# A change to a kernel

A Trainium2 kernel in raw Bass for eight cores. Each change is traced through the code before it is run; then its result is given, and at the end why.

## The inputs

From the reference program:

~~~python
D_MODEL = 1024
BATCH = 8
SEQ = 2048
DEPTH = 1
DEC_BATCH = 128
DEC_SEQ = 1
PAST_LEN = 16384
PAGE_SIZE = 128
PLE_DIM = 256
MIX_WIDTH = D_MODEL
GLA_HEADS = 4
GLA_WIDTH = MIX_WIDTH // 2
GLA_DV = GLA_WIDTH // GLA_HEADS
GLA_DK = GLA_DV // 2
GLA_RANK = 16
GLA_GATE_NORM = 16.0
GLA_CHUNK = 64
CONV_WIDTH = MIX_WIDTH - GLA_WIDTH
CONV_GROUPS = 8
CONV_K = 3
D_FF = ((8 * D_MODEL // 3 + 127) // 128) * 128
EPS = 1e-6
N_NORMS = 8
SPLIT_SIZES = (GLA_HEADS * GLA_DK, GLA_HEADS * GLA_DK, GLA_WIDTH, GLA_WIDTH, GLA_RANK, CONV_WIDTH, CONV_WIDTH, CONV_WIDTH)
IN_COLS = sum(SPLIT_SIZES)
kernel_name = "hymba_gla_shortconv_macaron_decoder_step"
def setup_inputs(seed: int = 0) -> dict:
    key = jax.random.key(seed)
    ks = jax.random.split(key, 24)
    nrm = lambda k, shape, scale: jax.random.normal(k, shape, jnp.float32) * scale
    D = D_MODEL
    return {
        "x_prompt": nrm(ks[0], (BATCH, SEQ, D), 1.0),
        "x_sample": nrm(ks[1], (DEC_BATCH, DEC_SEQ, D), 1.0),
        "state_gla": nrm(ks[2], (DEPTH, DEC_BATCH, GLA_HEADS, GLA_DK, GLA_DV), 1.0),
        "state_conv": nrm(ks[3], (DEPTH, DEC_BATCH, CONV_K - 1, CONV_WIDTH), 1.0),
        "p_prompt": nrm(ks[4], (DEPTH, BATCH, SEQ, PLE_DIM), 1.0),
        "p_sample": nrm(ks[5], (DEPTH, DEC_BATCH, DEC_SEQ, PLE_DIM), 1.0),
        "norm_g": 1.0 + nrm(ks[6], (DEPTH, N_NORMS, D), 0.05),
        "w_in": nrm(ks[7], (DEPTH, D, IN_COLS), D ** -0.5),
        "w_gate_up": nrm(ks[8], (DEPTH, GLA_RANK, GLA_HEADS * GLA_DK), GLA_RANK ** -0.5),
        "b_gate": nrm(ks[9], (DEPTH, GLA_HEADS * GLA_DK), 0.1),
        "gla_norm_g": 1.0 + nrm(ks[10], (DEPTH, GLA_DV), 0.05),
        "conv_w": nrm(ks[11], (DEPTH, CONV_K, CONV_WIDTH), CONV_K ** -0.5),
        "w_out": nrm(ks[12], (DEPTH, MIX_WIDTH, D), MIX_WIDTH ** -0.5),
        "ffn1_gate": nrm(ks[13], (DEPTH, D, D_FF), D ** -0.5),
        "ffn1_up": nrm(ks[14], (DEPTH, D, D_FF), D ** -0.5),
        "ffn1_down": nrm(ks[15], (DEPTH, D_FF, D), D_FF ** -0.5),
        "ffn2_gate": nrm(ks[16], (DEPTH, D, D_FF), D ** -0.5),
        "ffn2_up": nrm(ks[17], (DEPTH, D, D_FF), D ** -0.5),
        "ffn2_down": nrm(ks[18], (DEPTH, D_FF, D), D_FF ** -0.5),
        "w_ple_proj": nrm(ks[19], (DEPTH, PLE_DIM, D), PLE_DIM ** -0.5),
        "w_ple_gate": nrm(ks[20], (DEPTH, D, D), D ** -0.5),
    }
~~~

## The kernel

This version passes the check below. Parts that the changes do not touch are left out, as marked.

~~~python
import contextlib
import numpy as np
import concourse.bass as bass
import concourse.mybir as mybir
from concourse.bass_utils import run_bass_kernel_spmd
F32 = mybir.dt.float32
F32R = mybir.dt.float32r
AF = mybir.ActivationFunctionType
ALU = mybir.AluOpType
NCORES = 8
D = 1024
SEQ = 2048
NS = 16
DFF = 2816
NJ = DFF // 128
# ... lines 16 to 18 left out
TILES = [344] * 6
AHEAD = 6.0
RUN = 20.0
URGE = 2.0
# ... lines 23 to 28 stand in the diff
C_W = 392
C_OD, C_OV, C_UN, C_LN, C_NI = 0, 128, 256, 384, 512
CR_W = 640
class Ref:
# ... lines 33 to 35 left out
class Buf:
    def __init__(self, name, t, P, W):
        self.name, self.t, self.P, self.W = name, t, P, W
    def v(self, lo, hi, p0=0, p1=None, r=False, a=None, sl=None):
        p1 = self.P if p1 is None else p1
        ap = self.t[p0:p1, lo:hi]
        if r:
            ap = ap.bitcast(F32R)
        if a is not None:
            ap = ap.rearrange("p (a b) -> p a b", a=a)
            if sl is not None:
                ap = ap[:, :, sl[0]:sl[1]]
        return Ref(self.name, lo, hi, ap)
class Op:
    __slots__ = ("eng", "fn", "reads", "writes", "kw", "before", "after", "prio", "due")
    def __init__(self, eng, fn, reads, writes, kw, prio):
        self.eng, self.fn, self.reads, self.writes, self.kw, self.prio = eng, fn, reads, writes, kw, prio
        self.before, self.after, self.due = set(), [], None
class Prog:
    def __init__(self, nc, stack):
        self.nc, self.stack = nc, stack
        self.streams = {e: [] for e in ("pe", "act", "dve", "pool", "sp")}
# ... lines 58 to 60 left out
        self.known = {e: {} for e in self.streams}
        self.recs = {}
        self.out_tokens = []
        self.psum_names = set()
        self.done = {}
        self.free = {e: 0.0 for e in self.streams}
        self.link = 0.0
# ... lines 68 to 73 stand in the diff
    def psum(self, name):
        t = self.stack.enter_context(self.nc.psum_tensor("ps_" + name, [128, 512], F32))
        self.psum_names.add(name)
        return Buf(name, t, 128, 512)
    def _deps_read(self, r, deps, eng):
        ps = r.base in self.psum_names
        for rec in self.recs.get(r.base, []):
            if ps or (rec[0] < r.hi and r.lo < rec[1]):
                if rec[2] is not None:
                    deps.add(rec[2])
                if ps:
                    for k_, v_ in rec[3].items():
                        if not (k_[0] == "e" and k_[1] == eng):
                            deps.add((k_[0], k_[1], v_))
    def _deps_write(self, w, deps):
        ps = w.base in self.psum_names
        for rec in self.recs.get(w.base, []):
            if ps or (rec[0] < w.hi and w.lo < rec[1]):
                if rec[2] is not None:
# ... lines 93 to 95 left out
    def _split(self, base, lo, hi):
        out = []
        for rec in self.recs.setdefault(base, []):
            cuts = [rec[0]] + [x for x in (lo, hi) if rec[0] < x < rec[1]] + [rec[1]]
            for p, q in zip(cuts[:-1], cuts[1:]):
                out.append([p, q, rec[2], dict(rec[3])])
        self.recs[base] = out
        return out
    def _reg_read(self, r, tok):
        k_ = (tok[0], tok[1])
        at = r.lo
        for rec in sorted(self._split(r.base, r.lo, r.hi), key=lambda x: x[0]):
            if rec[0] < r.hi and r.lo < rec[1]:
                rec[3][k_] = max(rec[3].get(k_, 0), tok[2])
                if rec[0] > at:
                    self.recs[r.base].append([at, rec[0], None, {k_: tok[2]}])
                at = max(at, rec[1])
        if at < r.hi:
            self.recs[r.base].append([at, r.hi, None, {k_: tok[2]}])
    def _reg_write(self, w, tok):
        lst = [rec for rec in self._split(w.base, w.lo, w.hi) if not (w.lo <= rec[0] and rec[1] <= w.hi)]
        lst.append([w.lo, w.hi, tok, {}])
        self.recs[w.base] = lst
    def ready(self, eng, reads, writes):
        deps = set()
        for r in reads:
            self._deps_read(r, deps, eng)
        for w in writes:
            self._deps_write(w, deps)
        return max([self.done.get(d, 0.0) for d in deps if not (d[0] == "e" and d[1] == eng == "pe")] + [0.0]) + 0.1
# ... lines 126 to 135 left out
    def blocked(self, reads, writes):
        return any(self.clash(reads, writes, o) for o in self.pending)
    def op(self, eng, fn, reads=(), writes=(), **kw):
        reads, writes = list(reads), list(writes)
        if eng in ("pe", "pool"):
            self.settle([o for o in self.pending if self.clash(reads, writes, o)])
            return self.emit_op(eng, fn, reads, writes, **kw)
        new = Op(eng, fn, reads, writes, kw, self.prio)
        for o in self.pending:
            if self.clash(reads, writes, o):
                new.before.add(o)
                o.after.append(new)
        self.pending.append(new)
# ... lines 149 to 153 left out
    def emit_pending(self, o):
# ... lines 155 to 157 left out
        self.emit_op(o.eng, o.fn, o.reads, o.writes, **o.kw)
    def pick(self):
        best = None
        for o in self.pending:
            if o.before:
                continue
            if o.due is None:
                o.due = self.ready(o.eng, o.reads, o.writes)
            t = max(o.due, self.free[o.eng])
            tab = o.kw.get("table")
            turn = SWITCH if tab is not None and tab != self.table else 0.0
            key = (t + turn if o.due > self.free[o.eng] + 0.15 else self.free[o.eng], o.due - o.prio + turn)
            if best is None or key < best[0]:
# ... lines 171 to 176 stand in the diff
        for w in writes:
            self._deps_write(w, deps)
        if dma is None:
            self.seq[eng] += 1
            tok = ("e", eng, self.seq[eng])
# ... lines 182 to 187 left out
        start = max([self.free[eng]] + [self.done.get(d, 0.0) + 0.1 for d in deps if not (d[0] == "e" and d[1] == eng == "pe")])
        width = writes[0].hi - writes[0].lo if writes else 512
        if dma is None:
            if dur is None:
                dur = 0.19 + 0.00094 * min(width, 1376)
            if table is not None and table != self.table:
                dur += 1.28
                self.table = table
            self.free[eng] = start + dur
            self.done[tok] = start + dur
        else:
            self.free[eng] = start + (0.53 if eng == "pool" else 0.06)
            if eng == "pool":
# ... lines 201 to 205 left out
        for d in deps:
            key = (d[0], d[1])
            if d[0] == "e" and d[1] == eng and eng == "pe":
                continue
            if self.known[eng].get(key, 0) >= d[2]:
                continue
            need[key] = max(need.get(key, 0), d[2])
        for key, val in need.items():
            self.known[eng][key] = val
        self.streams[eng].append((sorted(need.items()), fn, tok, ndma))
# ... lines 216 to 219 left out
        if is_output:
            self.out_tokens.append(tok)
        return tok
    def finish_waits(self, eng="sp"):
        need = {}
        for d in self.out_tokens:
            key = (d[0], d[1])
            need[key] = max(need.get(key, 0), d[2])
        self.streams[eng].append((sorted(need.items()), None, None, 0))
    def emit(self, block):
# ... lines 230 to 232 left out
        def run(engname, e):
            for waits, fn, tok, ndma in prog.streams[engname]:
                for key, val in waits:
                    e.wait_ge(sem(key), val)
                if fn is None:
                    continue
                res = fn(e)
                if tok[0] == "e":
                    ins = res[-1] if isinstance(res, (list, tuple)) else res
                    ins.then_inc(prog.esem[tok[1]], 1)
                else:
                    lst = res if isinstance(res, (list, tuple)) else [res]
                    assert len(lst) == ndma
                    for ins in lst:
                        ins.then_inc(prog.dsem[tok[1]], 16)
        @block.tensor
        def _(e):
            run("pe", e)
        @block.scalar
        def _(e):
            run("act", e)
        @block.vector
        def _(e):
            run("dve", e)
        @block.gpsimd
        def _(e):
            run("pool", e)
        @block.sync
        def _(e):
            run("sp", e)
class Tile:
    def __init__(self, idx, t0, n, ns):
# ... lines 265 to 268 left out
        while lo < self.npr:
            hi = min(self.npr, lo + 128)
            self.chunks.append((lo, hi))
            lo = hi
        o = {}
        o["om"] = 0
# ... lines 275 to 284 left out
class Stream:
    def __init__(self, name, h, xn, W, rs, rq, sq, sb):
        self.name, self.h, self.xn, self.W, self.rs, self.rq, self.sq, self.sb = name, h, xn, W, rs, rq, sq, sb
        self.wi = 0
# ... lines 289 to 293 left out
        self.rel = 0
        self.nsq = 0
        self.work = 0.0
        self.end = 0.0
# ... lines 298 to 303 stand in the diff
        return nc.dram_tensor(name, list(shape), F32, kind="ExternalInput").ap()
    def dout(name, shape):
        return nc.dram_tensor(name, list(shape), F32, kind="ExternalOutput").ap()
    x_d = din("x", (D, NTOK))
# ... lines 308 to 311 left out
    csr_d = din("csr", (128, CR_W))
# ... lines 313 to 317 left out
    fA_d = [din(f"f{f}a", (NJ * 128, 2048)) for f in (1, 2)]
# ... lines 319 to 323 left out
    wg_d = din("wg", (2 * 128, 2048))
    wo_d = din("wo", (4 * 128, 2048))
    wpp_d = din("wpp", (4 * 128, 512))
    wpg_d = din("wpg", (4 * 128, 2048))
# ... lines 328 to 334 left out
    for i, n in enumerate(TILES):
        tiles.append(Tile(i, t0, n, NS if i == len(TILES) - 1 else 0))
# ... lines 337 to 340 left out
    with contextlib.ExitStack() as stack:
        P = Prog(nc, stack)
        cst = P.sbuf("cst", 128, C_W)
        csr = P.sbuf("csr", 128, CR_W)
# ... lines 345 to 359 left out
        banks = [P.psum(f"bank{i}") for i in range(8)]
        streams = []
        for i, nm in enumerate("AB"):
            streams.append(Stream(nm, P.sbuf("h" + nm, 128, 8 * NMAX), P.sbuf("xn" + nm, 128, 8 * NMAX),
                                  P.sbuf("W" + nm, 128, WMAX), P.sbuf("rs" + nm, 128, NMAX), P.sbuf("rq" + nm, 128, NMAX),
                                  P.sbuf("sq" + nm, 128, max(4 * NMAX, 1024)), banks[i]))
        for s_ in streams:
            s_.rT = P.sbuf("rT" + s_.name, 128, 4)
            s_.tg = [P.sbuf("tg%d" % i + s_.name, 128, NMAX) for i in range(2)]
            s_.uc = ucxs[streams.index(s_)]
# ... lines 370 to 378 left out
        held = set()
        cur = [streams[0]]
        last = {}
        def nb(hold=False):
            b = min((b_ for b_ in banks[2:] if b_.name not in held),
                    key=lambda b_: (P.blocked([], [b_.v(0, 512)]), P.ready("pe", [], [b_.v(0, 512)]), last.get(b_.name, 0)))
            rot["bank"] += 1
            last[b.name] = rot["bank"]
            if hold:
                held.add(b.name)
            return b
        def hold():
            while 6 - len(held) < 2:
                yield None
            return nb(True)
        def drop(b):
            held.discard(b.name)
# ... lines 396 to 399 left out
        def dma_in(eng, name, dst, src):
            P.op(eng, lambda e: e.dma_start(out=dst.ap, in_=src), writes=[dst], dma=name)
        def dma_out(name, dst_ap, src):
            P.op("sp", lambda e: e.dma_start(out=dst_ap, in_=src.ap), reads=[src], dma=name, is_output=True)
        def mms(groups, cover, extra=()):
            def fn(e):
                for out, pairs, first, last in groups:
                    n_ = len(pairs)
                    for i, (a, b) in enumerate(pairs):
                        ins = e.matmul(out.ap, a.ap, b.ap, start=(first and i == 0), stop=(last and i == n_ - 1))
                return ins
# ... lines 411 to 413 left out
                    rd += [a, b]
            us = sum(max(0.06 if a.ap.shape[-1] <= 16 else 0.111, (g[0].hi - g[0].lo) * 0.456e-3) for g in groups for a, b in g[1])
            P.op("pe", fn, reads=rd, writes=[cover], dur=us)
# ... lines 417 to 422 stand in the diff
                    ins = e.transpose(out.ap, in_.ap, idn.ap)
                return ins
            rd = []
            for _, i, d in items:
                rd += [i, d]
            P.op("pe", fn, reads=rd, writes=[cover], dur=0.25 * len(items))
        def act(out, in_, func, bias=None, scale=None):
            kw, rd = {}, [in_]
            for k, v in (("bias", bias), ("scale", scale)):
                if v is not None:
                    kw[k] = v.ap if isinstance(v, Ref) else v
                    if isinstance(v, Ref):
                        rd.append(v)
            table = "silu" if func in (AF.Silu, AF.Tanh) else "ln" if func in (AF.Ln, AF.Exp) else None
            P.op("act", lambda e: e.activation(out=out.ap, in_=in_.ap, func=func, **kw), reads=rd, writes=[out], table=table)
        def tt(out, in0, in1, op, eng="dve"):
            P.op(eng, lambda e: e.tensor_tensor(out=out.ap, in0=in0.ap, in1=in1.ap, op=op), reads=[in0, in1], writes=[out])
# ... lines 440 to 444 left out
        def ts(out, in0, s1, s2, op0, op1):
            rd = [in0] + ([s1] if isinstance(s1, Ref) else [])
            sc = s1.ap if isinstance(s1, Ref) else s1
            if op1 is None:
# ... lines 449 to 451 left out
        def cp(out, in_, eng="dve"):
            if eng == "act":
                act(out, in_, AF.Copy)
            else:
                P.op(eng, lambda e: e.tensor_copy(out=out.ap, in_=in_.ap), reads=[in_], writes=[out])
        def memset(ref, val=0.0, eng="dve"):
            P.op(eng, lambda e: e.memset(ref.ap, val), writes=[ref])
        ident = lambda k=128: cst.v(C_ID, C_ID + k, 0, k)
        eps1 = cst.v(C_EPS, C_EPS + 1)
# ... lines 461 to 463 left out
        def halves(d, blk):
            return [(d, blk, 0, 1024), (d, blk, 1024, 2048)]
        def ffn_w(f):
            o = []
            for j in range(NJ):
                o += [(fA_d[f], j, 1024, 2048), (fA_d[f], j, 0, 1024)]
            return o + [(fB_d[f], mh, 0, 1408) for mh in range(16)]
        def mix_w(smp):
            o = halves(wg_d, 0) + halves(wg_d, 1)
# ... lines 473 to 480 left out
            for m2 in range(4):
                o += halves(wo_d, m2)
            return o
        def ple_w():
            o = []
            for m2 in range(4):
                o += halves(wpg_d, m2) + [(wpp_d, m2, 0, 512)]
# ... lines 488 to 493 left out
        wst = {"issued": 0, "pos": 0}
        def pump(limit=None):
            freed = min(s.rel for s in streams)
            while wst["issued"] < len(order):
                i = wst["issued"]
                if i - freed >= NWS or (limit is not None and i >= limit):
                    return
                d, blk, w0, w1 = order[i]
                words = w1 - w0
                lo = wst["pos"]
                if lo + words > RW:
                    lo = 0
                if any(place[k][0] < lo + words and lo < place[k][1] for k in range(freed, i)):
                    return
                place.append((lo, lo + words))
                wst["pos"] = lo + words
                wst["issued"] += 1
                dst = WR.v(lo, lo + words, r=True)
                src = d[blk * 128:(blk + 1) * 128, w0:w1]
                P.op("pool", (lambda o, s: lambda e: e.dma_start(out=o.ap, in_=s))(dst, src), reads=gate0 if i == 2 else (), writes=[dst],
                     dma=f"ws{i % NWS}")
        def get(S, d, blk, w0=0):
            i = S.wi
            assert order[i][0] is d and order[i][1] == blk and order[i][2] == w0, (i, blk)
            while True:
                pump()
                if i < wst["issued"]:
                    break
                yield None
            S.wi += 1
            base, top = place[i]
            w = lambda lo, hi: WR.v(base + lo, base + hi, r=True)
            w.all = WR.v(base, top)
            return w
        def release(S):
            S.rel = S.wi if S.pin is None else min(S.wi, S.pin)
            pump()
        def later(fn, prio=0.0):
            keep, P.prio = P.prio, P.prio + prio
            fn()
# ... lines 534 to 538 left out
        def xv(S, c, n, r=True):
            return S.W.v((10 + c) * n, (11 + c) * n, r=r) if S.far else S.xn.v(c * n, (c + 1) * n, r=r)
        def raw(S, c, n, w=1, r=True):
# ... lines 542 to 550 left out
        def wv_(S, T, name, lo, hi, p0=0, p1=128, r=True, **kw):
            return S.W.v(T.o[name] + lo, T.o[name] + hi, p0, p1, r=r, **kw)
# ... lines 553 to 556 left out
        def pe(reads, writes=(), hot=False):
            return (list(reads), list(writes), hot)
# ... lines 559 to 561 left out
        def nsq(S, n, pair=False):
# ... lines 563 to 569 left out
        def stat(S, q, n, first, last):
            mm(S.sb.v(0, n), [(csr.v(C_OD, C_OD + 128, r=True), q)], first, last)
        def rsq(S, n, dst, eps):
            t = ta().v(0, n)
            P.prio = URGE
            act(t, S.sb.v(0, n), AF.Ln, bias=eps)
            act(dst.v(0, n), t, AF.Exp, scale=-0.5)
            P.prio = 0.0
        def flush(S, n, pend, seen, total, keep=0):
            while len(pend) > keep:
# ... lines 580 to 586 stand in the diff
                flush(S, n, pend, seen, total)
            rsq(S, n, S.rq, eps)
            nxt, cnt = [], [0]
            def add_pair(c):
                u = raw(S, c, n, 2)
                un = raw(S, c, n, 2, r=False)
                hp = S.h.v(c * n, (c + 2) * n)
                tt(two(u, n), two(un, n), both(S.rq.v(0, n), n), ALU.mult)
                tt(hp, hp, un, ALU.add)
            for c in range(0, 8, 2):
# ... lines 597 to 602 stand in the diff
                q = nsq(S, n, True)
                act(q, hp, AF.Square)
                for k in range(2):
                    act(xv(S, c + k, n), hv(S, c + k, n), AF.Identity, scale=gvec(gpre, c + k))
                nxt += [half_of(q, n, 0), half_of(q, n, 1)]
# ... lines 608 to 616 stand in the diff
                flush(S, n, pend, seen, total)
            return q
        def evac(S, T, m, bank, g, half, pend, seen, total):
            n = T.n
            at = lambda k: S.sq.v(k * n, (k + 1) * n)
            q = slot(S, (0, 1, 1, 2, 2, 3, 3, 0)[m], n, pend, seen, total)
# ... lines 623 to 627 left out
            if m == 3:
                tt(S.sq.v(0, n, r=True), at(0), at(1), ALU.add)
                pend.append(S.sq.v(0, n, r=True))
            if m == 5:
                pend.append(S.sq.v(2 * n, 3 * n, r=True))
            if m > 5:
                pend.append(q)
        def unit(S, w, n, lo, bank, hold=True):
            yield pe([xall(S, n), w.all], [bank.v(0, n)])
            mm(bank.v(0, n), [(w(lo + k * 128, lo + (k + 1) * 128), xv(S, k, n)) for k in range(8)])
# ... lines 638 to 640 left out
        def ffn(S, T, f, gpost, gnext, fetch=None, early=None):
            n = T.n
            hid = lambda j: hid_slot(S, j, n)
            enter_stage(S, n, 16 * NJ + 176)
            for j in range(NJ):
                if early is not None and j >= 8 and j < 16:
                    early(S, T, j - 8)
# ... lines 648 to 661 stand in the diff
                    act(t, t, AF.Silu)
                    drop(bg_)
                def gated(j=j, bu_=bu_, t=t):
                    tt(hid(j), bu_.v(0, n), t, ALU.mult)
                    drop(bu_)
                later(gate)
                later(gated)
            pend, seen = [], [0]
            for m in range(8):
                bk = yield from hold()
                for half in range(2):
                    w = yield from get(S, fB_d[f], 2 * m + half)
                    yield pe([hid(half * 11 + kk) for kk in range(11)] + [w.all] + (pend if half else []), [bk.v(0, n)])
                    if half:
                        flush(S, n, pend, seen, 5)
                    mm(bk.v(0, n), [(w(kk * 128, (kk + 1) * 128), hid(half * 11 + kk)) for kk in range(11)],
                       first=(half == 0), last=(half == 1))
                    release(S)
                def out(m=m, bk=bk):
                    evac(S, T, m, bk, gpost, True, pend, seen, 5)
                    drop(bk)
                    if m == 4:
                        t = ta().v(0, n)
                        act(t, S.rs.v(0, n), AF.Ln)
                        q = slot(S, 1, n, pend, seen, 5)
                        act(q, t, AF.Exp, scale=-2.0, bias=lneps)
                        pend.append(q)
# ... lines 689 to 695 stand in the diff
        def conv_unit(S, T, c, k):
            n = T.n
            if k == 0:
                while T.idx > 0 and not conv_done[T.idx - 1][c]:
                    yield None
            d, w0 = ((wca_d, 0), (wca_d, 1024), (wcb_d, 0))[k]
            w = yield from get(S, d, c, w0)
            b_ = yield from hold()
            yield from unit(S, w, n, 0, b_)
            release(S)
            u = S.uc
            if k == 0:
                tt(u.v(2, 2 + n), b_.v(0, n), S.rq.v(0, n), ALU.mult)
            elif k == 1:
                tt(u.v(2, 2 + n), b_.v(0, n), u.v(2, 2 + n), ALU.mult)
            else:
                conv_tail(S, T, c, b_)
            drop(b_)
# ... lines 714 to 716 left out
        def conv_tail(S, T, c, bb):
            n, npr = T.n, T.npr
            u = S.uc
            w0, w1, w2 = (sm.v(1 + c * 3 + j, 2 + c * 3 + j) for j in range(3))
            y1, y2 = tb(), tb()
            cp(u.v(0, 2), carry.v(c * 2, c * 2 + 2), "act")
            act(y1.v(0, npr), u.v(0, npr), AF.Identity, scale=w0)
# ... lines 724 to 726 left out
            if T.ns:
                c0 = scb.v(c * 2 * NS, c * 2 * NS + NS)
                c1 = scb.v(c * 2 * NS + NS, (c + 1) * 2 * NS)
                us = u.v(2 + npr, 2 + n)
                act(y1.v(npr, n), c0, AF.Identity, scale=w0)
                stt(y2.v(npr, n), c1, w1, y1.v(npr, n), ALU.mult, ALU.add)
                stt(y1.v(npr, n), us, w2, y2.v(npr, n), ALU.mult, ALU.add)
                cp(cso.v(c * 2 * NS, c * 2 * NS + NS), c1)
                cp(cso.v(c * 2 * NS + NS, (c + 1) * 2 * NS), us)
            tt(y1.v(0, n), y1.v(0, n), S.rs.v(0, n), ALU.mult)
            tt(wv_(S, T, "om", (4 + c) * n, (5 + c) * n), bb.v(0, n), y1.v(0, n), ALU.mult)
            conv_done[T.idx][c] = True
        def gla_norm(bo, w, osq_ref, eng="act"):
            bq = nb()
            mm(bq.v(0, w), [(csr.v(C_OV, C_OV + 128, r=True), osq_ref)])
            tl = ta().v(0, w)
            act(tl, bq.v(0, w), AF.Ln, bias=eps1)
# ... lines 744 to 748 left out
        def mixer(S, T):
# ... lines 750 to 758 left out
            bk = yield from hold()
            yield pe([xall(S, n)], [bk.v(0, n)])
            mm(bk.v(0, n, 0, 16), [(wrs.v(c * 16, (c + 1) * 16, r=True), xv(S, c, n)) for c in range(8)])
            tt(W.v(o["kz"], o["kz"] + n, 0, 16, r=True), bk.v(0, n, 0, 16), S.rs.v(0, n, 0, 16), ALU.mult)
# ... lines 763 to 772 stand in the diff
                    act(wv_(S, T, "om", i * n, (i + 1) * n), t, AF.Silu)
                    drop(bk)
                later(out)
            bt = yield from hold()
# ... lines 777 to 783 left out
            for k, (lo, hi, smp) in enumerate(secs):
                c = hi - lo
                bk = nb()
                mm(bk.v(0, 256, 0, c), [(W.v(o["kz"] + lo, o["kz"] + hi, 0, 16, r=True), wgu.v(0, 256, r=True))])
# ... lines 788 to 794 left out
                sps.append(mk)
# ... lines 796 to 800 left out
            E2 = wv_(S, T, "E", 0, 2 * n, r=False)
            I2 = wv_(S, T, "Einv", 0, 2 * n, r=False)
            I2r = wv_(S, T, "Einv", 0, 2 * n)
            for pp in range(2):
                bk = nb()
                groups = []
                for k, (lo, hi, smp) in enumerate(secs):
                    c = hi - lo
                    col = C_NI if smp else C_UN
                    groups.append((bk.v(lo, hi), [(sps[k](pp * 128, (pp + 1) * 128, c), csr.v(col, col + c, 0, c, r=True))], True, True))
                mms(groups, bk.v(0, n))
                act(wv_(S, T, "Einv", pp * n, (pp + 1) * n), bk.v(0, n), AF.Exp, scale=-1.0)
                act(wv_(S, T, "E", pp * n, (pp + 1) * n), bk.v(0, n), AF.Exp)
            yield from conv_chunk(S, T, 1)
            tt(two(I2r, n), two(I2, n), both(S.rs.v(0, n), n), ALU.mult)
            for pp in range(2):
                w = yield from get(S, wkq_d, 0, pp * 1024)
                bk = yield from hold()
                yield from unit(S, w, n, 0, bk)
                release(S)
                tt(wv_(S, T, "kt", pp * n, pp * n + npr), bk.v(0, npr), wv_(S, T, "Einv", pp * n, pp * n + npr, r=False), ALU.mult)
                if ns:
                    tt(wv_(S, T, "kt", pp * n + npr, (pp + 1) * n), bk.v(npr, n), S.rs.v(npr, n), ALU.mult)
                drop(bk)
            tt(two(I2r, n), two(E2, n), both(S.rs.v(0, n), n), ALU.mult)
            for pp in range(2):
                w = yield from get(S, wkq_d, 1, pp * 1024)
                bk = yield from hold()
                yield from unit(S, w, n, 0, bk)
                release(S)
                for hh in range(2):
                    hd, p0 = 2 * pp + hh, hh * 64
                    stt(wv_(S, T, "qtz", hd * n, hd * n + npr, p0, p0 + 64), bk.v(0, npr, p0, p0 + 64), 0.125,
                        wv_(S, T, "Einv", pp * n, pp * n + npr, p0, p0 + 64, r=False), ALU.mult, ALU.mult)
                    if ns:
                        stt(wv_(S, T, "qtz", hd * n + npr, (hd + 1) * n, p0, p0 + 64), bk.v(npr, n, p0, p0 + 64), 0.125,
                            S.rs.v(npr, n, p0, p0 + 64), ALU.mult, ALU.mult)
                drop(bk)
            def vrow(k, lo_, hi_, c):
                if secs[k][2]:
                    return vts.v(lo_, hi_, 0, c, r=True)
                return wv_(S, T, "vt", k * 512 + lo_, k * 512 + hi_, 0, c)
            for h2 in range(2):
                w = yield from get(S, wv_d, h2)
                for k, (lo, hi, smp) in enumerate(secs):
                    c = hi - lo
                    bk = yield from hold()
                    yield pe([w.all], [bk.v(0, 256)])
                    mm(bk.v(0, 256, 0, c), [(S.xn.v(kk * n + lo, kk * n + hi, r=True), w(kk * 256, (kk + 1) * 256)) for kk in range(8)])
                    if k == len(secs) - 1:
                        release(S)
# ... lines 852 to 855 left out
            def kz_build(lo, hi):
                c = hi - lo
                bt = nb()
                transposes([(bt.v(pp * 128, (pp + 1) * 128, 0, c), wv_(S, T, "kt", pp * n + lo, pp * n + hi, r=False), ident()) for pp in range(2)],
# ... lines 860 to 864 left out
            def step_a(s):
                lo, hi = T.chunks[s]
                c = hi - lo
                ba = nb()
                mms([(ba.v(hd * 128, hd * 128 + c, 0, c), [(wv_(S, T, "kt", (hd // 2) * n + lo, (hd // 2) * n + hi),
# ... lines 870 to 879 left out
            def step_c(s, am):
# ... lines 881 to 884 left out
                bo, bu = nb(True), nb()
                mms([(bo.v(hd * 128, hd * 128 + c), [(Sr[k % 2].v((hd // 2) * 128, (hd // 2 + 1) * 128, r=True),
                                                     wv_(S, T, "qtz", hd * n + lo, hd * n + hi)),
# ... lines 888 to 903 left out
            def step_d(s, bo, oq):
                lo, hi = T.chunks[s]
                c = hi - lo
                bq = nb()
                mm(bq.v(0, 4 * c), [(csr.v(C_OV, C_OV + 128, r=True), oq.v(512, 512 + 4 * c, r=True))])
                tl = ta().v(0, 4 * c)
                act(tl, bq.v(0, 4 * c), AF.Ln, bias=eps1)
# ... lines 911 to 926 left out
            if last_pass:
                for c in range(2, 4):
                    yield from conv_chunk(S, T, c)
                if ns:
                    S.pin = S.wi
                sgs = []
                for k in range(4):
                    w = yield from get(S, sg_d, 0, k * 1024)
                    sgs.append(w)
                    release(S)
# ... lines 937 to 939 left out
            def piece():
                for v in sg:
                    if v == "unit":
# ... lines 943 to 945 left out
            if ns:
                go = True
                for _ in range(2 * NS):
# ... lines 949 to 951 left out
            for s in range(nch):
                lo, hi = T.chunks[s]
                yield pe([wv_(S, T, "kt", 0, 2 * n), wv_(S, T, "qtz", 0, 4 * n)])
                am = step_a(s)
                if prev is not None:
# ... lines 957 to 968 left out
            if T.idx == len(tiles) - 1:
                dma_out("o_glap", glap_d.rearrange("a p v -> p a v"), Sst.v(0, 256, a=2))
                bk = nb()
# ... lines 972 to 975 left out
                for j in range(2):
                    bk = nb()
                    transposes([(bk.v(c * 128, (c + 1) * 128, 0, NS), cso.v(c * 2 * NS + j * NS, c * 2 * NS + (j + 1) * NS), ident()) for c in range(4)],
                               bk.v(0, 512))
                    t = tb()
# ... lines 981 to 999 stand in the diff
            kz_build(npr, n)
            kept = S.sq.v(0, 512, 0, NS, r=True)
            act(kept, W.v(o["kz"], o["kz"] + 512, 0, NS), AF.Copy)
# ... lines 1003 to 1018 left out
            for g in range(ng):
                yield "unit"
# ... lines 1021 to 1023 left out
                for pp in range(2):
                    sg, sn = decay(g, pp)
                    bk = yield from hold()
                    base = (g % 2) * 1024
                    prs = []
                    for hh in range(2):
                        hd = 2 * pp + hh
                        rv = S.xn.t[0:NS, base:base + 512 * G].bitcast(F32R).rearrange("p (a b) -> p a b", a=G)[:, :, hd * 128:(hd + 1) * 128]
                        prs.append((S.sq.v(pp * 256 + hh * 128, pp * 256 + (hh + 1) * 128, 0, NS, r=True),
                                    Ref(S.xn.name, base, base + 512 * G, rv)))
                    yield pe([S.xn.v(base, base + 512 * G)], [bk.v(0, 256)])
                    mm(bk.v(0, 256), prs)
                    tt(sg, sn, bk.v(0, 256), ALU.add)
                    drop(bk)
                    new.append((sg, sn))
                yield "unit"
                for pp in range(2):
# ... lines 1041 to 1043 left out
                    for b in range(G):
# ... lines 1045 to 1048 left out
                        groups.append((bo.v(col, col + 2), [(WR.v(sg.lo + b * 128, sg.lo + (b + 1) * 128, r=True), q2)], True, True))
# ... lines 1050 to 1054 left out
            yield "unit"
            yield pe([oq])
            t2 = gla_norm(bo, 64, oq)
            for hd in range(4):
                pp, hh = hd // 2, hd % 2
                src = t2.t[:, 0:64].rearrange("p (a b c) -> p a b c", a=2, b=NS)[:, pp, :, hh]
                P.op("dve", (lambda a_, b_, c_: lambda e: e.tensor_tensor(out=a_, in0=b_, in1=c_, op=ALU.mult))(
                    W.t[:, hd * n + npr:(hd + 1) * n].bitcast(F32R), W.t[:, hd * n + npr:(hd + 1) * n], src),
                    reads=[W.v(hd * n + npr, (hd + 1) * n), t2.v(0, 64)], writes=[W.v(hd * n + npr, (hd + 1) * n)])
        def load_p(S, T):
            for k2 in range(2):
                dma_in("pool", "pin%d%s" % (k2, S.name), wv_(S, T, "p", k2 * T.n, (k2 + 1) * T.n), p_d[k2 * 128:(k2 + 1) * 128, T.t0:T.t0 + T.n])
# ... lines 1067 to 1070 left out
        def load_x(S, T):
            for c in range(8):
                dst = S.W.v((10 + c) * T.n, (11 + c) * T.n, r=True)
                dma_in("pool", "xin%d%s" % (c, S.name), dst, x_src(T, c))
# ... lines 1075 to 1080 stand in the diff
                tt(q, hv(S, c, n), hv(S, c, n), ALU.mult)
                nxt.append(q)
# ... lines 1083 to 1091 stand in the diff
            flush(S, n, pend, seen, 8)
            rsq(S, n, S.rq, eps4)
            for c in range(8):
                def leave(c=c):
                    om = S.W.v(c * n, (c + 1) * n)
                    stt(S.W.v(c * n, (c + 1) * n, r=True), om, gvec(7, c), S.rq.v(0, n), ALU.mult, ALU.mult)
                    tt(hv(S, c, n), hv(S, c, n), om, ALU.add)
                    dma_out("oy%d%s" % (c, S.name), y_d[c * 128:(c + 1) * 128, T.t0:T.t0 + n], hv(S, c, n))
                later(leave, LEAVE)
        def ple(S, T, N):
            n = T.n
            enter_stage(S, n, 80)
            pend, seen = [], [0]
            bx, xq, xseen = None, [], [0]
            if N is not None:
                bx = yield from hold()
            def xsum(keep):
                while len(xq) > keep:
                    mm(bx.v(0, n), [(csr.v(C_OD, C_OD + 128, r=True), xq.pop(0))], xseen[0] == 0, xseen[0] == 7)
                    xseen[0] += 1
            def xprep(c):
                xr = S.W.v((10 + c) * n, (11 + c) * n)
                q = S.W.v((18 + c % 4) * n, (19 + c % 4) * n, r=True)
                act(q, xr, AF.Square)
                ts(S.W.v((10 + c) * n, (11 + c) * n, r=True), xr, gvec(0, c), None, ALU.mult, None)
                xq.append(q)
            for m in range(8):
# ... lines 1119 to 1131 stand in the diff
                    xprep(m)
                yield pe([wp_.all, wv_(S, T, "p", 0, 2 * n)], [bp_.v(0, n)])
                mm(bp_.v(0, n), [(wp_((q * 2 + k) * 128, (q * 2 + k + 1) * 128), wv_(S, T, "p", k * n, (k + 1) * n)) for k in range(2)])
                if q == 1:
                    release(S)
                t = tgate(S, n)
                def gate(bg_=bg_, t=t):
                    tt(t, bg_.v(0, n), S.rs.v(0, n), ALU.mult)
                    act(t, t, AF.Tanh, scale=0.5)
                    drop(bg_)
                def out(m=m, bp_=bp_, t=t):
                    omr = lambda r: S.W.v(m * n, (m + 1) * n, r=r)
                    stt(omr(True), t, 1.0, bp_.v(0, n), ALU.add, ALU.mult)
                    drop(bp_)
                    flush(S, n, pend, seen, 8, 3)
                    sqr = nsq(S, n)
                    act(sqr, omr(False), AF.Square)
                    pend.append(sqr)
                later(gate)
                later(out)
            if N is None:
                yield from turn(S, T, pend, seen)
# ... lines 1154 to 1158 left out
            act(t, bx.v(0, n), AF.Ln, bias=eps1)
# ... lines 1160 to 1163 left out
            S.tail = lambda: turn(S, T, pend, seen)
        def stream_prog(S, mine):
            yield from enter(S, mine[0])
            for k, T in enumerate(mine):
# ... lines 1168 to 1170 left out
                def fetch(T=T, N=N):
                    load_p(S, T)
                    if N is not None:
# ... lines 1174 to 1177 left out
        for c in range(8):
            load_h(streams[0], tiles[0], c)
        dma_in("sp", "c_cst", cst.v(0, C_W), cst_d[:, :])
        dma_in("pool", "c_csr", csr.v(0, CR_W, r=True), csr_d[:, :])
        pump(2)
        for c in range(8):
            load_h(streams[1], tiles[1], c)
        gate0 = [streams[1].h.v(0, 8 * tiles[1].n)]
        memset(Sst.v(0, 256))
# ... lines 1187 to 1192 stand in the diff
        def step(k):
            cur[0] = streams[k]
            P.prio = 0.0
            try:
                asks[k] = next(progs[k])
            except StopIteration:
                alive[k] = False
                asks[k] = None
                streams[k].rel = len(order)
                pump()
        steps = 0
        while any(alive) or P.pending:
            for k in range(2):
                if alive[k] and asks[k] is None:
                    step(k)
            now = P.free["pe"]
            soon = P.pick()
            if soon is not None and soon[1] <= now + LOOK:
# ... lines 1211 to 1213 left out
            for k in range(2):
                if not alive[k] or asks[k] is None:
                    continue
                rd, wr, hot = asks[k]
                if P.blocked(rd, wr):
                    continue
                r = P.ready("pe", rd, wr)
                if r <= now:
                    lead = streams[0].work - streams[1].work
                    if streams[0].stage != streams[1].stage:
                        want = k == 1
                    else:
                        want = (k == 0) == (lead < AHEAD or streams[0].end - streams[0].work < RUN)
# ... lines 1227 to 1229 left out
                if best is None or rank < best[0]:
                    best = (rank, k)
            if soon is not None and (best is None or (best[0][0] == 1 and soon[1] <= best[0][1])):
                P.emit_pending(soon[2])
                continue
            if best is None:
                steps += 1
# ... lines 1237 to 1243 stand in the diff
                dma_in("sp", "c_sc", scb.v(0, 4 * 2 * NS), sc_d[:, :])
                dma_in("pool", "c_wgu", wgu.v(0, 256, r=True), wgu_d[:, :])
                dma_in("pool", "c_wr", wrs.v(0, 128, r=True), wr_d[:, :])
        assert all(s.wi == len(order) for s in streams)
# ... lines 1248 to 1253 left out
def _prep_shared(inp):
# ... lines 1255 to 1257 left out
    csr = np.zeros((128, CR_W), f32)
    cst[:, C_ID:C_ID + 128] = np.eye(128)
    csr[:, C_OD:C_OD + 128] = 1.0 / D
    csr[:, C_OV:C_OV + 128] = 1.0 / 128
    tri = np.triu(np.ones((128, 128)))
    csr[:, C_UN:C_UN + 128] = tri * (-1.0 / 16)
    csr[:, C_LN:C_LN + 128] = (1.0 - tri) * (-1.0 / 16)
    cst[:, C_MK:C_MK + 128] = tri
    csr[:, C_NI:C_NI + 128] = np.eye(128) * (-1.0 / 16)
# ... lines 1267 to 1271 left out
    sh["csr"] = csr
# ... lines 1273 to 1307 left out
def kernel(**inputs):
# ... lines 1309 to 1311 left out
    for c in range(NCORES):
# ... lines 1313 to 1319 left out
        in_maps.append(m)
# ... lines 1321 to 1332 left out
~~~

## The check

Each version is built for the chip and then run in the instruction-level simulator with its race detector on. The run must end, and the outputs must be finite and agree with the reference within bounds. A version can fail by a data race, a semaphore race, a deadlock, NaN or inf, wrong values, a read of memory that it has not written, or a refusal by the build. The simulator fills memory that was never written with NaN and refuses most reads of bytes that still belong to an earlier tile.

## Change 1, to the kernel above

~~~diff
--- before.py
+++ after.py
@@ -23,6 +23,7 @@
 LOOK = 0.4
 LEAVE = -20.0
 SWITCH = 4.0
+WARM = 0.6
 NWS = 20
 COMPUTE = ("pe", "act", "dve", "pool")
 C_ID, C_MK, C_ONE, C_EPS = 0, 128, 256, 384
@@ -68,6 +69,7 @@
         self.table = None
         self.pending = []
         self.prio = 0.0
+        self.warm = None
     def sbuf(self, name, P, W):
         t = self.stack.enter_context(self.nc.sbuf_tensor("sb_" + name, [P, W], F32))
         return Buf(name, t, P, W)
@@ -171,6 +173,12 @@
                 best = (key, t, o)
         return best
     def emit_op(self, eng, fn, reads=(), writes=(), dma=None, ndma=1, is_output=False, dur=None, table=None):
+        if eng == "pe" and self.warm is not None:
+            idle = self.ready("pe", reads, writes) - self.free["pe"]
+            if idle > WARM:
+                fill, self.warm = self.warm, None
+                fill(WARM * idle)
+                self.warm = fill
         deps = set()
         for r in reads:
             self._deps_read(r, deps, eng)
@@ -298,6 +306,7 @@
         self.stage = 0
         self.far = False
         self.tail = None
+        self.lead = []
 def build_program():
     nc = bass.Bass("TRN2", target_bir_lowering=False)
     def din(name, shape):
@@ -417,6 +426,19 @@
             cur[0].work += us
         def mm(out, pairs, first=True, last=True):
             mms([(out, pairs, first, last)], out)
+        def warm(us):
+            k = int(us / 0.157)
+            free = [b_ for b_ in banks[2:] if b_.name not in held and not P.blocked([], [b_.v(0, 512)])
+                    and P.ready("pe", [], [b_.v(0, 512)]) <= P.free["pe"] + 0.1]
+            a, b = csr.v(C_OD, C_OD + 128, r=True), csr.v(0, 344, r=True)
+            if k < 1 or not free or P.ready("pe", [b], []) > P.free["pe"] + 0.1:
+                return
+            out = free[0].v(0, 344)
+            def fn(e):
+                for _ in range(k):
+                    ins = e.matmul(out.ap, a.ap, b.ap, start=True, stop=True)
+                return ins
+            P.emit_op("pe", fn, [a, b], [out], dur=0.157 * k)
         def transposes(items, cover):
             def fn(e):
                 for out, in_, idn in items:
@@ -580,7 +602,32 @@
                 q = pend.pop(0)
                 stat(S, q, n, seen[0] == 0, seen[0] == total - 1)
                 seen[0] += 1
-        def boundary(S, T, pend, seen, total, gpre, eps):
+        def begin(S, n, specs):
+            out = []
+            for d, blk, w0 in specs:
+                pump()
+                if S.wi >= wst["issued"] or 6 - len(held) < 3:
+                    break
+                w = yield from get(S, d, blk, w0)
+                out.append((w, nb(True)))
+            S.lead = [b for w, b in out]
+            return out
+        def feed(S, n, units, c0, c1):
+            if units:
+                yield pe([xv(S, c, n) for c in range(c0, c1)] + [w.all for w, b in units], [b.v(0, n) for w, b in units], True)
+                for w, b in units:
+                    mm(b.v(0, n), [(w(k * 128, (k + 1) * 128), xv(S, k, n)) for k in range(c0, c1)], c0 == 0, c1 == 8)
+            if c1 == 8:
+                release(S)
+        def prod(S, n, d, blk, w0):
+            if S.lead:
+                return S.lead.pop(0)
+            w = yield from get(S, d, blk, w0)
+            b = yield from hold()
+            yield from unit(S, w, n, 0, b)
+            release(S)
+            return b
+        def boundary(S, T, pend, seen, total, gpre, eps, specs):
             n = T.n
             if pend:
                 yield pe(pend, [S.sb.v(0, n)], True)
@@ -597,6 +644,7 @@
                 P.prio = URGE + 8 - c
                 add_pair(c)
             S.far = False
+            units = yield from begin(S, n, specs)
             for c in range(0, 8, 2):
                 P.prio = URGE + 8 - c
                 hp = S.h.v(c * n, (c + 2) * n)
@@ -608,9 +656,11 @@
                 if c >= 2:
                     yield pe(nxt[0:2], [S.sb.v(0, n)], True)
                     flush(S, n, nxt, cnt, 8, 2)
+                    yield from feed(S, n, units, c - 2, c)
             yield pe(nxt, [S.sb.v(0, S.sb.W)], True)
             flush(S, n, nxt, cnt, 8)
             rsq(S, n, S.rs, eps1)
+            yield from feed(S, n, units, 6, 8)
         def slot(S, k, n, pend, seen, total):
             q = S.sq.v(k * n, (k + 1) * n, r=True)
             if any(p.lo == q.lo for p in pend):
@@ -648,14 +698,8 @@
                 if j == 1 and S.tail is not None:
                     yield from S.tail()
                     S.tail = None
-                w = yield from get(S, fA_d[f], j, 1024)
-                bu_ = yield from hold()
-                yield from unit(S, w, n, 0, bu_)
-                release(S)
-                w = yield from get(S, fA_d[f], j, 0)
-                bg_ = yield from hold()
-                yield from unit(S, w, n, 0, bg_)
-                release(S)
+                bu_ = yield from prod(S, n, fA_d[f], j, 1024)
+                bg_ = yield from prod(S, n, fA_d[f], j, 0)
                 t = tgate(S, n)
                 def gate(bg_=bg_, t=t):
                     tt(t, bg_.v(0, n), S.rs.v(0, n), ALU.mult)
@@ -689,7 +733,7 @@
                 later(out)
             if fetch is not None:
                 fetch()
-            yield from boundary(S, T, pend, seen, 5, gnext, 0.0)
+            yield from boundary(S, T, pend, seen, 5, gnext, 0.0, [((wg_d, wpg_d)[f], 0, 0), ((wg_d, wpg_d)[f], 0, 1024)])
         gla_done = [False] * len(tiles)
         conv_done = [[False] * 4 for _ in tiles]
         gk = {"k": 0}
@@ -763,10 +807,7 @@
             drop(bk)
             tt(S.rq.v(0, n), S.rs.v(0, n), S.rs.v(0, n), ALU.mult)
             for i in range(4):
-                w = yield from get(S, wg_d, i // 2, (i % 2) * 1024)
-                bk = yield from hold()
-                yield from unit(S, w, n, 0, bk)
-                release(S)
+                bk = yield from prod(S, n, wg_d, i // 2, (i % 2) * 1024)
                 def out(i=i, bk=bk):
                     t = tgate(S, n)
                     tt(t, bk.v(0, n), S.rs.v(0, n), ALU.mult)
@@ -981,19 +1022,34 @@
                     cp(t.v(0, 512, 0, NS), bk.v(0, 512, 0, NS), "act")
                     dma_out("o_convs%d" % j, convs_d[:, j * 512:(j + 1) * 512], t.v(0, 512, 0, NS))
             pend, seen = [], [0]
-            ks = [4, 5, 6, 7, 0, 1, 2, 3]
+            early = []
+            for m in range(2):
+                pump()
+                if S.wi >= wst["issued"] or 6 - len(held) < 3:
+                    break
+                w = yield from get(S, wo_d, 0, m * 1024)
+                bk = nb(True)
+                yield pe([W.v(4 * n, 8 * n), w.all], [bk.v(0, n)])
+                mm(bk.v(0, n), [(w(k * 128, (k + 1) * 128), wv_(S, T, "om", k * n, (k + 1) * n)) for k in range(4, 8)], True, False)
+                early.append((w, bk))
             for m in range(8):
-                w = yield from get(S, wo_d, m // 2, (m % 2) * 1024)
-                bk = yield from hold()
+                if m < len(early):
+                    w, bk = early[m]
+                    ks = range(4)
+                else:
+                    w = yield from get(S, wo_d, m // 2, (m % 2) * 1024)
+                    bk = yield from hold()
+                    ks = [4, 5, 6, 7, 0, 1, 2, 3]
                 yield pe([W.v(0, 8 * n), w.all], [bk.v(0, n)])
                 flush(S, n, pend, seen, 4, 1)
-                mm(bk.v(0, n), [(w(k * 128, (k + 1) * 128), wv_(S, T, "om", k * n, (k + 1) * n)) for k in ks])
-                release(S)
+                mm(bk.v(0, n), [(w(k * 128, (k + 1) * 128), wv_(S, T, "om", k * n, (k + 1) * n)) for k in ks], m >= len(early), True)
+                if m >= len(early) - 1:
+                    release(S)
                 def out(m=m, bk=bk):
                     evac(S, T, m, bk, 3, False, pend, seen, 4)
                     drop(bk)
                 later(out)
-            yield from boundary(S, T, pend, seen, 4, 4, eps1)
+            yield from boundary(S, T, pend, seen, 4, 4, eps1, [(fA_d[1], 0, 1024), (fA_d[1], 0, 0)])
         def sample_gla(S, T, sgs, kz_build):
             n, npr = T.n, T.npr
             W, o = S.W, T.o
@@ -1075,6 +1131,7 @@
         def enter(S, T):
             n = T.n
             nxt, cnt = [], [0]
+            units = yield from begin(S, n, [(fA_d[0], 0, 1024), (fA_d[0], 0, 0)])
             for c in range(8):
                 act(xv(S, c, n), hv(S, c, n), AF.Identity, scale=gvec(0, c))
                 q = nsq(S, n)
@@ -1083,9 +1140,11 @@
                 if c >= 1:
                     yield pe([nxt[0]], [S.sb.v(0, S.sb.W)], True)
                     flush(S, T.n, nxt, cnt, 8, 1)
+                    yield from feed(S, n, units, c - 1, c)
             yield pe(nxt, [S.sb.v(0, S.sb.W)], True)
             flush(S, T.n, nxt, cnt, 8)
             rsq(S, T.n, S.rs, eps1)
+            yield from feed(S, n, units, 7, 8)
         def turn(S, T, pend, seen):
             n = T.n
             yield pe(pend, [S.sb.v(0, n)], True)
@@ -1119,13 +1178,19 @@
                 if m % 2 == 0:
                     ws = []
                     for q in range(2):
-                        w = yield from get(S, wpg_d, m // 2, q * 1024)
+                        w = None
+                        if m > 0 or q >= len(S.lead):
+                            w = yield from get(S, wpg_d, m // 2, q * 1024)
                         ws.append(w)
                     wp_ = yield from get(S, wpp_d, m // 2)
                 q = m % 2
-                bg_ = yield from hold()
-                bp_ = yield from hold()
-                yield from unit(S, ws[q], n, 0, bg_)
+                if S.lead:
+                    bg_ = S.lead.pop(0)
+                    bp_ = yield from hold()
+                else:
+                    bg_ = yield from hold()
+                    bp_ = yield from hold()
+                    yield from unit(S, ws[q], n, 0, bg_)
                 flush(S, n, pend, seen, 8, 2)
                 if N is not None:
                     xsum(2)
@@ -1187,6 +1252,7 @@
         memset(Sr[0].v(0, 256))
         memset(carry.v(0, 8))
         ts(nglh.v(0, 64), ngl.v(0, 64), 0.5, 0.0, ALU.mult, ALU.add)
+        P.warm = warm
         progs = [stream_prog(streams[0], tiles[0::2]), stream_prog(streams[1], tiles[1::2])]
         asks = [None, None]
         alive = [True, True]
@@ -1237,7 +1303,7 @@
                 assert steps < 100000, "both streams wait"
                 continue
             step(best[1])
-            if steps == 0 and streams[0].wi == 1:
+            if steps == 0 and streams[0].wi >= 1:
                 steps = 1
                 dma_in("sp", "c_sm", sm.v(0, 16), sm_d[:, :])
                 dma_in("sp", "c_bg", bgb.v(0, 256), bg_d[:, :])
~~~

### Trace

**Step 1, the hunks in order.**
- `WARM = 0.6` and `self.warm`: constants for filler work.
- `emit_op`: before a PE op whose modelled idle exceeds 0.6, calls `fill`.
- `self.lead`: a list of held PSUM banks per stream.
- `warm(us)`: k matmuls reading csr columns 0..344 into an unheld bank, columns 0..344.
- `begin`, `feed`, `prod`: take up to two weights and banks, accumulate chunk by chunk, then hand the bank on.
- `boundary`, `enter`: interleave `feed` with the statistics matmuls.
- `ffn`, `mixer`: `prod` replaces get, hold, unit, release.
- End of mixer: up to two `early` half sums over k = 4..7.
- `ple`: takes leads for m = 0 and 1.
- `P.warm = warm`, and `wi >= 1` for the late constant loads.

**Step 2, can filler read csr before it is written?** `dma_in("pool", "c_csr", ...)` goes through `op`, which emits pool ops at once, and `P.warm = warm` comes later. `emit_op("pe", fn, [a, b], [out])` computes dependencies from the records, so the stream waits on the DMA token. `ready` only decides whether filler is worth issuing. Columns 0..344 lie inside CR_W = 640.

**Step 3, operands of the filler.** The stationary operand is [128,128] and the moving one [128,344], both float32r; the output takes 344 × 4 = 1376 bytes, inside a 2048-byte bank. Every unit with n = 344 has the same shape.

**Step 4, can filler overwrite live PSUM data?** It skips held banks and banks with a clashing pending op. `ready` also drops PE-on-PE dependencies, so a bank just written by PE with no reader registered looks free. Danger needs another PE emission between an unheld bank's matmul and its reader. `gla_norm` has `mm(bq...)`, then `act(tl, bq...)`. `Einv` has one `mms`, then two `act`. Those readers become pending at once, so `blocked` excludes the bank. In `step_c`, `bo` is held and `bu` is not; the lines after are left out. No printed unheld bank has that gap. A filler choosing the bank of the op about to be emitted lands before it, and that op starts with `start=True`; continued accumulations sit in held banks or `banks[0:2]`, which `banks[2:]` excludes.

**Step 5, does filler race a past reader on another engine?** `_deps_write` treats the PSUM bank as a whole and adds readers' tokens, and the waits are emitted. `_reg_write` drops the old readers on 0..344, but PE has waited for them. The Trainium skill's PSUM page says matmuls start and complete in program order, so later PE writers inherit that wait.

**Step 6, recursion.** `fill, self.warm = self.warm, None` disables nesting, and it is restored after. The real op's `deps` set is built afterwards.

**Step 7, `begin` and `feed` accumulation.** For c0,c1 = 0,2: `first` is true, `last` false. For 2,4 and 4,6 both are false. For 6,8 `last` is true. In `enter` it runs 0,1 up to 7,8. Two units sit in different banks, so one start flag clears no other sum. Each `xv` is written by the `act(xv...)` issued earlier in program order; `feed(c-2, c)` follows chunk c's writes. `S.far = False` precedes `begin`, so writer and feeder name the same xn slice.

**Step 8, weight lifetime.** `release` runs only at `c1 == 8`; before it, `S.rel` stays at or below these indices, and `pump` refuses overlap with `range(freed, i)`. With no units, `release` sets rel to `S.wi`, where all earlier slices are already used. Order: ffn takes (j,1024),(j,0), matching specs; wg, wpg and wo take halves 0 and 1024.

**Step 9, lead counts 0, 1, 2 in the consumers.** ffn with one lead: `bu_` pops, `bg_` gets (0,0), the next in order. ple with one: q=0 gives None and q=1 gets 1024; m=0 pops, m=1 runs `unit(ws[1])`. With two: both None, both popped, and `wpp` is next. The None is never used.

**Step 10, `early`.** m = 0,1 sum k = 4..7 with start. The later pass has `m >= len(early)` false, so it continues with k = 0..3 and stops. Release occurs at each m from 1 on for length two, and at each m for one or zero. Banks are held until `drop(bk)` in `out`, after the reads are pending. Conv outputs fill om 4..7 and are tracked through W.

**Step 11, bank deadlock?** `hold` proceeds only with at most 4 held. In ple with N present, a stream holds leads 2 + bx 1 and wants bp. If the other stream also holds 2 leads, the total is 5: A waits for bp, B for bx, and neither drops. `begin` admits A=2 and then B=2, since 6-2=4 and 6-3=3 pass its test. So the state is reachable if B runs `begin` while A is still in the boundary before ple.

**Step 12, does the schedule reach it?** While both stages match, `streams[0].end - streams[0].work < RUN` prefers A over its last 20 µs, so A may lead by more than AHEAD = 6. A boundary costs about 7 µs of modelled Vector work plus reductions, near 10 µs. A lead of about 20 µs gets A into ple first. A then holds 3 while B's down loop holds at most 1 (`out` drops at once); bp makes 5 and A moves on. If B begins then, with A at 3, B gets only one lead. NWS = 20 keeps the streams too close for A in ple with B at the mixer. Mixer and ffn are lighter: kz holds one bank and drops it, ffn pops without holding. The stagger is favourable, but no printed line guarantees it.

**Step 13, late constants.** `streams[0].wi` reaches 2 in the first step, so `>= 1` fires after the first chosen step; `== 1` would have missed it. The loads now come earlier, ahead of the conv reads of `sm`.

**Step 14, weighing.** Data, flags and weight lifetimes close. The riskiest new access is the filler's write into an unheld bank, closed by the `held` and `blocked` tests. The open risk is the bank-hold cycle in ple, depending on a modelled stagger that appears to avoid it. The forecast is a pass, with deadlock as the main alternative.

Verdict before the run: it passes the check (chance of passing: 70 in 100).

### Result

The version passed the check. It also gave the right result on a Trainium2 chip.

## Why change 1 passed

A near version read memory that it had not written, or went out of bounds:

~~~text
RuntimeError: Attempt to read data for sbuf tensor sb_wrs (id: 13) accessed memory that's uninitialized
~~~

From that version to this one:

~~~diff
--- before.py
+++ after.py
@@ -1132,5 +1132,5 @@
             n = T.n
             nxt, cnt = [], [0]
-            units = yield from begin(S, n, [(fA_d[0], j, w0) for j in range(2) for w0 in (1024, 0)])
+            units = yield from begin(S, n, [(fA_d[0], 0, 1024), (fA_d[0], 0, 0)])
             for c in range(8):
                 act(xv(S, c, n), hv(S, c, n), AF.Identity, scale=gvec(0, c))
@@ -1304,5 +1304,5 @@
                 continue
             step(best[1])
-            if steps == 0 and streams[0].wi == 1:
+            if steps == 0 and streams[0].wi >= 1:
                 steps = 1
                 dma_in("sp", "c_sm", sm.v(0, 16), sm_d[:, :])
~~~

The easiest break is the late constant load. `begin` calls `get` for each spec. Where a weight is already issued and banks are free, `get` raises `S.wi` without yielding. `enter` runs `begin` before its first yield, so with two specs `streams[0].wi` is 2 when the driver first regains control. It is never seen as 1. The test after `step(best[1])` is now `streams[0].wi >= 1`, so `c_sm`, `c_bg`, `c_sc`, `c_wgu` and `c_wr` are issued after the first chosen step.

The near version asked for four specs and kept `== 1`. With no bank held, `6 - len(held) < 3` admits all four, so its count jumps to 4. The DMA into `wrs` is never traced, and the simulator reports `sb_wrs` uninitialized; the likely reader is the mixer matmul on `wrs.v(...)`. Cutting the specs to two would not cure that alone, since 2 also skips 1 (not run). Before the change, the first `get` stood in `ffn`, followed by the yield in `unit`, so 1 was visible.

The deciding rule comes from the code: a dependency record cannot order a write that is never traced. The other additions close too. `start` is set once per held bank, `release` waits for the last chunk, and filler avoids held and blocked banks.

The trace in hindsight. Step 13 decided it: the count reaches 2 before the test, and `== 1` would have missed it. It names only `sm`, while the message names `wrs`, loaded in the same block. Step 12 rests on an estimated stagger. The build ran to its end, so step 11's cycle, leads 2 + `bx` 1 + the other stream's leads 2 = 5 held, is not met in this fixed schedule; the passing version has no guard against it with other timings (not run). Step 4 leans on left-out lines after `step_c` takes `bu`; the pass shows no wrong result there, in the simulator or on the chip.

To carry over. When a change takes several weights before a generator's first yield, check every driver test that compares the progress counter for equality. A one-time DMA behind `== 1` is silently skipped once the counter moves by more than one between tests.
